# A change to a kernel

A Trainium2 kernel in Tile. Each change is traced through the code before it is run; then its result is given, and at the end why.

## The inputs

From the reference program:

~~~python
D_MODEL = 2048
BATCH = 1
SEQ = 256
DEPTH = 2
NORM_EPS = 1e-6
MLSTM_HEADS = 8
MLSTM_DQK = D_MODEL // 16
MLSTM_DV = D_MODEL // 8
MLSTM_CHUNK = 64
SSD_D_INNER = D_MODEL
SSD_HEADDIM = 64
SSD_HEADS = SSD_D_INNER // SSD_HEADDIM
SSD_STATE = 128
SSD_GROUPS = 8
SSD_CONV = 4
SSD_CHUNK = 128
ATTN_HEADS = 16
ATTN_HEAD_DIM = D_MODEL // ATTN_HEADS
MOBA_BLOCK = 256
MOBA_TOPK = 3
MOBA_Q_CHUNK = 16
ROPE_THETA = 10000.0
D_FF = (8 * D_MODEL + 3 * 256 - 1) // (3 * 256) * 256
MLSTM_QK_W = MLSTM_HEADS * MLSTM_DQK
MLSTM_V_W = MLSTM_HEADS * MLSTM_DV
SSD_BC_W = SSD_GROUPS * SSD_STATE
SSD_XBC_W = SSD_D_INNER + 2 * SSD_BC_W
IN_SPLITS = (MLSTM_QK_W, MLSTM_QK_W, MLSTM_V_W, MLSTM_V_W, MLSTM_HEADS, MLSTM_HEADS,
             SSD_D_INNER, SSD_XBC_W, SSD_HEADS)
IN_COLS = sum(IN_SPLITS)
MIX_W = MLSTM_V_W + SSD_D_INNER
kernel_name = 'hybrid_mlstm_ssd_moba_block'
~~~

The reference program's inputs, by name, type and shape:

~~~text
x: float32 [1, 256, 2048]
l0_norm_mix: float32 [2048]
l0_w_in: float32 [2048, 12336]
l0_mlstm_gate_bias: float32 [16]
l0_mlstm_norm: float32 [2048]
l0_ssd_conv_w: float32 [4, 4096]
l0_ssd_conv_b: float32 [4096]
l0_ssd_dt_bias: float32 [32]
l0_ssd_a_log: float32 [32]
l0_ssd_d: float32 [32]
l0_ssd_norm: float32 [2048]
l0_w_out: float32 [4096, 2048]
l0_norm_ffn: float32 [2048]
l0_ffn_gate: float32 [2048, 5632]
l0_ffn_up: float32 [2048, 5632]
l0_ffn_down: float32 [5632, 2048]
l1_norm_mix: float32 [2048]
l1_w_qkv: float32 [2048, 6144]
l1_w_o: float32 [2048, 2048]
l1_norm_ffn: float32 [2048]
l1_ffn_gate: float32 [2048, 5632]
l1_ffn_up: float32 [2048, 5632]
l1_ffn_down: float32 [5632, 2048]
final_norm: float32 [2048]
~~~

## The kernel

This version passes the check below. Parts that the changes do not touch are left out, as marked.

~~~python
from contextlib import ExitStack, nullcontext
import numpy as np
import concourse.bass as bass
import concourse.tile as tile
from concourse import mybir
from concourse._compat import with_exitstack
F32 = mybir.dt.float32
F32R = mybir.dt.float32r
AF = mybir.ActivationFunctionType
OP = mybir.AluOpType
AX = mybir.AxisListType
PSUM = bass.MemoryType.PSUM
DRAM = bass.MemoryType.DRAM
P = 128
T = 256
NT = T // P
D = 2048
KD = D // P
DFF = 5632
STRIP = 512
KC = 2
EPS = 1e-6
NEG = -1e30
MH, MDK, MDV = 8, 128, 256
SH, SHD, SG = 32, 64, 8
AH, AHD = 16, 128
C_Q, C_K, C_V, C_O, C_I, C_F, C_Z, C_X, C_B, C_C, C_DT = (
    0, 1024, 2048, 4096, 6144, 6152, 6160, 8208, 10256, 11280, 12304)
WT = 2
PLAN_X = "PSPSPSPP"
PLAN_X4 = "PSPSSPSP"
PLAN_LATE = "PPPSPSPP"
PLAN_O = "PPPPPSPP"
PLAN_SEAM = "PPPPSPSP"
PLAN_H = {4: ("PSPSPSPP", "PSPSPSPP"), 3: ("PSPSPP", "PSPSPP")}
PLAN_H_LATE = "PPSPSP"
STAGING = tuple({tag: 1} for tag in "raw1 raw2 wh1 wh2 wl1 raw0 wh0 wl0 wl2".split())
MIXER = ({"raw": 4, "wh": 3, "wl": 3}, {"cb": 1}, {"rows": 3}, {"hm": 2}, {"gap": 192}, {"ba": 4}, {"cols": 2}, {"wide": 2}, {"rb": 1})
JOIN = ({"rawx": 1}, {"gap": 256}, {"blk": 2})
FFN = ({"rawx": 1}, {"skh": 3}, {"blk": 4}, {"pre": 1})
ATTN = ({"blk": 4}, {"qk": 4}, {"v": 2}, {"rope": 1, "mask": 1}, {"rb": 1})
def _host_constants():
    idx = np.arange(P)
    ident = np.eye(P, dtype=np.float32)
    tri = np.where(idx[None, :] >= idx[:, None], 0.0, NEG).astype(np.float32)
    upto = np.ascontiguousarray(tri.T)
    mask_ls = np.concatenate([upto, np.zeros((P, P), np.float32), upto], axis=1)
    half = AHD // 2
    expo = -np.arange(half, dtype=np.float32) / np.float32(half)
    inv = np.power(10000.0, expo.astype(np.float64)).astype(np.float32)
    ang = (np.arange(T, dtype=np.float32)[None, :] * inv[:, None]).astype(np.float64)
    cos, sin = np.cos(ang).astype(np.float32), np.sin(ang).astype(np.float32)
    rope = np.concatenate([np.concatenate([cos, cos]), np.concatenate([-sin, sin])], axis=1)
    return {"ident": ident, "mask_sl": tri, "mask_ls": mask_ls, "rope": rope}
@with_exitstack
def hybrid_trunk(ctx: ExitStack, tc: tile.TileContext, a: dict, out: bass.AP):
    nc = tc.nc
    pad = ctx.enter_context(tc.tile_pool(name="pad", bufs=1))
    pad.tile([P, 32], F32, name="pad")
    res = ctx.enter_context(tc.tile_pool(name="res", bufs=6))
    cst = ctx.enter_context(tc.tile_pool(name="cst", bufs=1))
    sml = ctx.enter_context(tc.tile_pool(name="sml", bufs=2))
    pad2 = ctx.enter_context(tc.tile_pool(name="pad2", bufs=1))
    pad2.tile([P, 56], F32, name="pad2")
    tmp = ctx.enter_context(tc.tile_pool(name="tmp", bufs=9))
    psm = ctx.enter_context(tc.tile_pool(name="psm", bufs=1, space=PSUM))
    drp = ctx.enter_context(tc.tile_pool(name="drp", bufs=1, space=DRAM))
    x_in = a["x"][0]
    out2 = out[0]
    stage = {"guards": [], "pools": []}
    staging = []
    def open_pool(name, pools):
        for i, tags in enumerate(pools):
            guard = tc.tile_pool(name=f"{name}{i}", bufs=1, reuse_waits="tile")
            pool = guard.__enter__()
            if "gap" in tags:
                pool.tile([P, tags["gap"] // 4], F32, name="gap")
            yield guard, pool, tags
    def close_stage():
        for guard in reversed(stage["guards"]):
            guard.__exit__(None, None, None)
        stage["guards"], stage["pools"] = [], []
    def open_stage(name, pools):
        close_stage()
        for guard, pool, tags in open_pool(name, pools):
            stage["guards"].append(guard)
            stage["pools"].append((pool, tags))
        stage["spare"] = any("rawx" in tags for tags in pools)
    def open_staging():
        close_stage()
        for guard, pool, tags in open_pool("st", STAGING):
            ctx.callback(guard.__exit__, None, None, None)
            staging.append((pool, tags))
    def held_tile(tag, shape, name, dt=F32):
        for pool, tags in stage["pools"] + staging:
            if tag in tags:
                return pool.tile(shape, dt, tag=tag, name=name, bufs=tags[tag])
        raise KeyError(tag)
    def unit(kind, shape, name, dt=F32):
        if not staging:
            return held_tile(kind, shape, name, dt)
        if kind == "raw" and stage["spare"]:
            turn["spare"] = turn.get("spare", -1) + 1
            if turn["spare"] % 4 == 3:
                return held_tile("rawx", shape, name, dt)
        turn[kind] = turn.get(kind, -1) + 1
        return held_tile(f"{kind}{turn[kind] % 3}", shape, name, dt)
    def blk(shape, name, dt=F32):
        return held_tile("blk", shape, name, dt)
    def slot_a(shape, name, dt=F32):
        return held_tile("ba", shape, name, dt)
    def slot_b(shape, name, dt=F32):
        return held_tile("rows", shape, name, dt)
    def wide(shape, name, dt=F32):
        return held_tile("wide", shape, name, dt)
    def long(shape, name, dt=F32):
        return res.tile(shape, dt, tag="res", name=name)
    def t2(shape, name, dt=F32):
        return tmp.tile(shape, dt, tag="tmp", name=name)
    def small(shape, name, dt=F32):
        return res.tile(shape, dt, tag="small", name=name, bufs=PLAN_X.count("S"))
    turn = {"acc": 0, "aux": 0}
    ring = {"aux": (6, 7)}
    def bank(i, name):
        return psm.tile([P, 512], F32, tag=f"b{i}", name=name)
    def two_banks(i, name):
        return psm.tile([P, 2, 512], F32, tag=f"q{i}", name=name)
    def acc_banks(name):
        turn["acc"] += 1
        i = (turn["acc"] - 1) % 3
        if i == 2:
            return [bank(4, name), bank(5, name)]
        both = two_banks(i, name)
        return [both[:, 0, :], both[:, 1, :]]
    def aux_bank(name):
        turn["aux"] += 1
        return bank(ring["aux"][(turn["aux"] - 1) % len(ring["aux"])], name)
    open_stage("m", MIXER)
    ones = cst.tile([P, P], F32, name="ones")
# ... lines 140 to 142 left out
    def keep_busy(n):
        for _ in range(n):
            tc.keep_in_program_order(nc.tensor.matmul(idle[:, :P], ones, ones, start=True, stop=True))
# ... lines 146 to 150 left out
    def load_x(k, n=2):
        i = k % (KD // 2)
        nc.sync.dma_start(xraw[2 * k // KD][:, i:i + n, :], by_k[:, k:k + n, :])
    pv = cst.tile([P, P], F32, name="pv")
    table = sml.tile([P, 1], F32, tag="rs", name="table")
    nc.scalar.activation(table, ones[:, :1], AF.Copy, scale=ones[:, :1])
    col1 = lambda v: v.rearrange("(a b) -> a b", b=1)
    alog = cst.tile([64, 1], F32, name="alog")
    nc.gpsimd.memset(alog, 0.0)
    ident_r = cst.tile([P, P], F32R, name="ident_r")
    ident = ident_r.bitcast(F32)
    G_MIX0, G_FFN0, G_MIX1, G_FFN1, G_ML, G_SS, G_CB = 0, 16, 32, 48, 64, 80, 96
    mhalf = cst.tile([P, 16], F32, name="mhalf")
    nc.gpsimd.memset(mhalf, -0.5)
    def rsqrt_mean(dst, src, n):
        m = sml.tile([P, 16], F32, tag="rs", name="rs")
        w = src.shape[-1]
        nc.vector.tensor_scalar(m[:, :w], src, 1.0 / n, EPS, op0=OP.mult, op1=OP.add)
        nc.gpsimd.tensor_tensor(dst, m[:, :w], mhalf[:, :w], op=OP.pow)
    def split(h, l, src, gain=None):
        if gain is None:
            return nc.scalar.copy(h, src), nc.vector.tensor_sub(l, src, h.bitcast(F32))
        return (nc.scalar.activation(h, src, AF.Copy, scale=gain),
                nc.vector.scalar_tensor_tensor(l, src, gain, h.bitcast(F32), op0=OP.mult, op1=OP.subtract))
# ... lines 175 to 177 left out
    def later(wait, name, fn, *args):
        pending.append((clock[0] + wait, len(pending), name, fn, args))
    def run_until(keep):
        while pending:
            nxt = min(pending, key=lambda p: p[:2])
            if keep(nxt):
                break
            pending.remove(nxt)
            nxt[3](*nxt[4])
    def tick():
        clock[0] += 1
        run_until(lambda p: held[0] or p[0] > clock[0])
    def need(name):
        if any(q[2] == name for q in pending):
            assert not held[0], name
            run_until(lambda p: not any(q[2] == name for q in pending))
    class KT:
        def __init__(self, name, n, home=blk):
            self.name, self.blocks, self.home, self.sums = name, [None] * (n // 4), home, {}
        def block(self, b):
            if self.blocks[b] is None:
                self.blocks[b] = self.home([P, 4, 2, T], f"{self.name}{b}", F32R)
            return self.blocks[b]
        def parts(self, k):
            need((self.name, k // 4))
            b = self.block(k // 4)
            return b[:, k % 4, 0, :], b[:, k % 4, 1, :]
        def both(self, k):
            need((self.name, k // 4))
            return self.block(k // 4)[:, k % 4, :, :].rearrange("p a b -> p (a b)")
    def transpose_split(kt, b, src, gcol, half):
        pt = aux_bank("p_tr")
        for j in range(2):
            for t in range(NT):
                c = (2 * half + j) * P
                to = pt[:, j * T + t * P:j * T + (t + 1) * P]
                if src[t].dtype == F32R:
                    nc.tensor.transpose(to.bitcast(F32R), src[t][:, c:c + P], ident_r)
                else:
                    nc.tensor.transpose(to, src[t][:, c:c + P], ident)
        with tc.high_priority(offset=1200 if kt.name in ("x1", "x2", "x3") else 0):
            turned(kt, b, pt.rearrange("p (a b) -> p a b", a=2), gcol, half)
    def turned(kt, b, pair, gcol, half):
        blk_ = kt.block(b)
        ks = slice(2 * half, 2 * half + 2)
        summed = 2 * b + half in kt.sums
# ... lines 224 to 240 left out
    def activation_sums(a, gains):
# ... lines 242 to 250 left out
            sk = held_tile("skh", [P, 4, 2, P], "skh", F32R)
        split(sk[:, :, 0, :], sk[:, :, 1, :], sf)
        return sk
    def sums_of(kt, j, gains=True):
        need((kt.name, j // 2))
        pair = kt.block(j // 2)[:, 2 * (j % 2):2 * (j % 2) + 2, :, :]
        xg = t2([P, 2, T], "xg")
        nc.vector.tensor_add(xg, pair[:, :, 0, :].bitcast(F32), pair[:, :, 1, :].bitcast(F32))
        kt.sums[j] = activation_sums(xg, gains)
    def transpose_later(kt, b, src, gcol, wait, step=1):
        for half in range(2):
            later(wait + half * step, (kt.name, b), transpose_split, kt, b, src, gcol, half)
    def row_norm(name, ss4):
        ss = sml.tile([P, NT], F32, tag="ss", name="ss" + name)
        nc.vector.tensor_reduce(ss, ss4, axis=AX.X, op=OP.add)
        r = cst.tile([P, NT], F32, name="r" + name)
        rsqrt_mean(r, ss, D)
        pb = aux_bank("p_rb")
        for t in range(NT):
            dg = t2([P, P], "dg")
            nc.vector.tensor_scalar(dg, ident, r[:, t:t + 1], None, op0=OP.mult)
            nc.tensor.matmul(pb[:, t * P:(t + 1) * P], ones, dg, start=True, stop=True)
        rb = held_tile("rb", [P, T], "rb" + name)
        nc.scalar.copy(rb, pb[:, :T])
        return r, rb
    def chunks(w, col, nk, lead=None):
        n = 4 if staging else KC
        for k in range(0, nk, KC):
            if k % n == 0:
                raw = unit("raw", [P, n, STRIP], "raw")
                wh = unit("wh", [P, n, STRIP], "wh", F32R)
                wl = unit("wl", [P, n, STRIP], "wl", F32R)
            rows = w[k * P:(k + KC) * P, col:col + STRIP].rearrange("(a p) f -> p a f", p=P)
            ks = slice(k % n, k % n + KC)
            if k == 0 and lead is not None:
                for i, eng in enumerate((nc.scalar, nc.sync)):
                    eng.dma_start(raw[:, i, :], rows[:, i, :])
                with tc.high_priority(offset=2000):
                    for i in range(KC):
                        with tc.issue_after(cast.ins) if i else nullcontext():
                            xh, xl = lead(i)
                        with tc.issue_after(xh.ins):
                            cast = nc.scalar.copy(wh[:, i, :], raw[:, i, :])
                with tc.high_priority(offset=800), tc.issue_after(xl.ins):
                    for i in range(KC):
                        nc.vector.tensor_sub(wl[:, i, :], raw[:, i, :], wh[:, i, :].bitcast(F32))
            else:
                nc.sync.dma_start(raw[:, ks, :], rows)
                with tc.high_priority(offset=800):
                    nc.scalar.copy(wh[:, ks, :], raw[:, ks, :])
                    nc.vector.tensor_sub(wl[:, ks, :], raw[:, ks, :], wh[:, ks, :].bitcast(F32))
            yield k, wh[:, ks, :], wl[:, ks, :]
    def lin_w(w, col, kt, nk, ready=None, lead=None):
        banks = acc_banks("acc_w") + acc_banks("acc_w")
        for k0, wh, wl in chunks(w, col, nk, lead):
            if ready is not None:
                ready(k0, None)
            def high(f, kk):
                return nc.tensor.matmul(banks[f], wh[:, kk, f * P:(f + 1) * P], kt.both(k0 + kk), start=k0 + kk == 0,
                                        stop=False, skip_group_check=True)
            def low(f, kk):
                nc.tensor.matmul(banks[f][:, :T], wl[:, kk, f * P:(f + 1) * P], kt.parts(k0 + kk)[0], start=False,
                                 stop=k0 + kk == nk - 1, skip_group_check=True)
            each = [(f, kk) for f in range(4) for kk in range(KC)]
            if k0 + KC < nk:
                for f, kk in sorted(each, key=lambda e: e[1]) if ready is not None and k0 == 0 else each:
                    last = high(f, kk)
                if ready is not None:
                    ready(k0 + 1, last)
                for f, kk in each:
                    low(f, kk)
            else:
                for f, kk in each:
                    high(f, kk)
                    low(f, kk)
            tick()
        return banks
    def lin_a(w, col, kt, nk):
        banks = acc_banks("acc_a")
        for k0, wh, wl in chunks(w, col, nk):
            for t in range(NT):
                ts = slice(t * P, (t + 1) * P)
                for kk in range(KC):
                    xh, xl = kt.parts(k0 + kk)
                    nc.tensor.matmul(banks[t], xh[:, ts], wh[:, kk, :], start=k0 + kk == 0, stop=False)
                    nc.tensor.matmul(banks[t], xh[:, ts], wl[:, kk, :], start=False, stop=False)
                    nc.tensor.matmul(banks[t], xl[:, ts], wh[:, kk, :], start=False, stop=k0 + kk == nk - 1)
            tick()
        return banks
    def lin_sum(bank, dst):
        one = nc.scalar.copy(dst, bank[:, T:])
        return one, nc.vector.tensor_add(dst, bank[:, :T], dst)
    def lin_scaled(bank, dst, rb):
        s = t2([P, T], "ls")
        lin_sum(bank, s)
        nc.vector.tensor_mul(dst, s, rb)
    def weights(src, row, summed):
        shape = [P, 4, STRIP]
        raw = unit("raw", shape, "raw")
        for i, (w, col) in enumerate(src):
            nc.sync.dma_start(raw[:, 2 * i:2 * i + 2, :],
                              w[row:row + 2 * P, col:col + STRIP].rearrange("(a p) f -> p a f", p=P))
        def parts(of, cuts):
            h = unit("wh", shape, "wh", F32R)
            l = unit("wl", shape, "wl", F32R)
            for c in cuts:
                nc.scalar.copy(h[:, c, :], of[:, c, :])
            for c in cuts:
                nc.vector.tensor_sub(l[:, c, :], of[:, c, :], h[:, c, :].bitcast(F32))
            return h, l
        with tc.high_priority(offset=800):
            if not summed:
                return parts(raw, (slice(0, 2), slice(2, 4)))
            sums = unit("raw", shape, "sums")
            nc.vector.tensor_sub(sums[:, 0:2, :], raw[:, 2:4, :], raw[:, 3:0:-2, :])
            nc.vector.tensor_sub(sums[:, 2, :], raw[:, 2, :], sums[:, 1, :])
            first = parts(raw, (slice(0, 3),))
            nc.vector.tensor_sub(sums[:, 3, :], raw[:, 0, :], sums[:, 2, :])
            return first + parts(sums, (slice(0, 2), slice(2, 4)))
    halved = slice(0, STRIP // 2), slice(STRIP // 2, STRIP)
    def block(src, kt, row, nk, plan, after_sums=None, lead=1, pairs=None, ahead=()):
        n = nk // 2
        pairs = list(pairs[:plan.count("S")]) if pairs else [j for j in range(n) if plan[j] == "S"]
        rest = [j for j in range(n) if j not in pairs]
        order = [(pairs if kind == "S" else rest).pop(0) for kind in plan]
        F = [None] * 4
        both = [None] * 2
        pre = None
        E = {}
        def add(dst, a, b, start, stop):
            (ah, al), (bh, bl) = a, b
            nc.tensor.matmul(dst, ah, bh, start=start, stop=False)
            nc.tensor.matmul(dst, ah, bl, start=False, stop=False)
            nc.tensor.matmul(dst, al, bh, start=False, stop=stop)
        first_s, last_s = plan.find("S"), plan.rfind("S")
        joint = "pre" in [tag for _, tags in stage["pools"] for tag in tags] and not turn.get("gains")
        joined = None
        turn["aux"] = 0
        group = []
        for i_, j in enumerate(order):
            for when, fn, *args in ahead:
                if when == i_:
                    fn(*args)
            for i in range(i_, min(i_ + 3, n)):
                if plan[i] == "S" and order[i] not in kt.sums:
                    sums_of(kt, order[i])
            if plan[i_] == "S":
                held[0] = True
                wh, wl, sh, sl = weights(src, row + 2 * j * P, True)
                tok = lambda k, t: tuple(x[:, t * P:(t + 1) * P] for x in kt.parts(k))
                k2, k1 = 2 * j, 2 * j + 1
                a11, a12, a22 = tok(k1, 0), tok(k2, 0), tok(k2, 1)
                sk = kt.sums[j]
                s1, s2, s3, s4 = [(sk[:, i, 0, :], sk[:, i, 1, :]) for i in range(4)]
                b21, b11, b22 = [(wh[:, i, :], wl[:, i, :]) for i in range(3)]
                t3, t1, t2_, t4 = [(sh[:, i, :], sl[:, i, :]) for i in range(4)]
                prod = {1: (a11, b11), 2: (a12, b21), 3: (s4, b22), 4: (a22, t4),
                        5: (s1, t1), 6: (s2, t2_), 7: (s3, t3)}
                for p in (2, 3, 1, 7, 5, 6, 4):
                    if p in (2, 3, 4):
                        i = p - 2
                        add(F[i], *prod[p], start=False, stop=False)
                    else:
                        if p not in E:
                            E[p] = bank({1: 4, 7: 5, 5: 6, 6: 7}[p], "acc_e")
                        add(E[p], *prod[p], start=i_ == first_s, stop=i_ == last_s)
                if i_ == last_s:
                    if joint:
                        four = held_tile("pre", [P, 4, STRIP], "pre")
                        pre = [four[:, i, :] for i in range(4)]
                        joined = [four[:, 2 * t:2 * t + 2, :] for t in range(NT)]
# ... lines 422 to 425 left out
                    with tc.high_priority(offset=1600 if lead == 1 else 400):
# ... lines 427 to 434 left out
                        if after_sums is not None:
                            after_sums(pre, joined)
            else:
                group.append((j, weights(src, row + 2 * j * P, False)))
                if len(group) < lead and i_ < n - 1 and n - i_ <= lead:
                    continue
                for i in range(4):
                    t, s = divmod(i, 2)
                    first = F[i] is None
                    if first:
                        if s == 0:
                            both[t] = two_banks(t, "acc_f")
                        F[i] = both[t][:, s, :]
                    for cut in halved if len(group) == lead == 2 and i == 3 else (slice(0, STRIP),):
                        for jj, (wh, wl) in group:
                            for kk in range(2):
                                xh, xl = kt.parts(2 * jj + kk)
                                ts = slice(t * P, (t + 1) * P)
                                add(F[i][:, cut], (xh[:, ts], xl[:, ts]), (wh[:, 2 * s + kk, cut], wl[:, 2 * s + kk, cut]),
                                    start=first and jj == group[0][0] and kk == 0,
                                    stop=jj == order[-1] and kk == 1 and cut.stop == STRIP)
                group = []
            tick()
            if i_ == last_s:
                held[0] = False
        return F, pre, both, joined
    def sumsq(acc, src, j=None):
        j = t2([P, src.shape[-1]], "sq") if j is None else j
        nc.scalar.activation(j, src, AF.Square, accum_out=acc)
    w_in = a["l0_w_in"]
    xt0 = KT("xa", KD, long)
    ss0 = cst.tile([P, NT, 4], F32, name="ss0")
    def split_x(j, x):
        return split(xt0.block(j // 4)[:, j % 4, 0, :], xt0.block(j // 4)[:, j % 4, 1, :], x, first_x[:, j:j + 1])
    def first_pair(j):
        return split_x(j, first_x[:, KD + j * T:KD + (j + 1) * T])
    def input_ready(k, last):
        if k % 2 == 0 and k < KD:
            if k + 2 < KD:
                load_x(k + 2)
            for j in range(max(k, KC), k + 2):
                with tc.high_priority(offset=750):
                    split_x(j, xraw[2 * k // KD][:, j % (KD // 2), :])
# ... lines 478 to 484 left out
    gbias = cst.tile([96, 1], F32, name="gbias")
    nc.gpsimd.memset(gbias, 0.0)
    d_bc = cst.tile([P, SH], F32, name="d_bc")
    dsrc = a["l0_ssd_d"]
    mask_sl = cst.tile([P, P], F32, name="mask_sl")
# ... lines 490 to 503 left out
    convw = cst.tile([P, P], F32, name="convw")
    convb = cst.tile([P, 32], F32, name="convb")
    sgn = cst.tile([64, 1], F32, name="sgn")
    nc.gpsimd.memset(sgn[0:32], -1.0)
    nc.gpsimd.memset(sgn[32:64], 1.0)
    lam = cst.tile([64, 1], F32, name="lam")
    for dst, c0, s in ((qT, C_Q, 1), (kT, C_K, 0), (kT, C_K, 1)):
# ... lines 511 to 522 left out
        if s == 0:
# ... lines 524 to 529 left out
            rh0 = cst.tile([P, NT], F32, name="rh0")
# ... lines 531 to 537 left out
    wgh = held_tile("cb", [P, KD, 96], "wgh", F32R)
# ... lines 539 to 543 left out
        xh, xl = xt0.parts(k)
# ... lines 545 to 586 left out
    scr = drp.tile([SH + MH, T], F32, name="scr")
    nc.gpsimd.dma_start(scr[0:MH], cum[0:8])
    nc.gpsimd.dma_start(scr[MH:MH + SH], cum[32:64])
    cols = held_tile("cols", [P, NT, P], "cols")
    ncols = held_tile("cols", [P, NT, P], "ncols")
    def turn_cols():
        pc = aux_bank("p_cols")
        for t in range(NT):
            nc.tensor.transpose(pc[:, t * P:(t + 1) * P], colsrc[:, t * P:(t + 1) * P], ident)
        nc.vector.tensor_copy(cols, pc[:, :T].rearrange("p (a b) -> p a b", a=NT))
        nc.vector.tensor_scalar(ncols, cols, -1.0, None, op0=OP.mult)
    later(4, "cols", turn_cols)
    CU, CCS, CDT, CEM = 0, 32, 64, 96
    W3 = T + P
    def decay_rows(first, home):
        rb = home([P, 4, W3], "rows4")
        for lo, l0, n in ((0, 0, T), (T, P, P)):
            nc.gpsimd.dma_start(rb[:, :, lo:lo + n],
                                bass.AP(tensor=scr.tensor, offset=scr.offset + first * T + l0,
                                        ap=[[0, P], [T, 4], [1, n]]))
        return rb
    def masked(rb):
        for lo in (0, T):
            nc.vector.tensor_add(rb[:, :, lo:lo + P], rb[:, :, lo:lo + P],
                                 mask_sl[:, None, :].to_broadcast([P, 4, P]))
    def decay(row, bias):
        e = t2([P, W3], "dec")
        nc.scalar.activation(e[:, :T], row[:, :T], AF.Exp, bias=bias[0])
        nc.scalar.activation(e[:, T:], row[:, T:], AF.Exp, bias=bias[1])
        return e
    v = [slot_a([P, MH, MDV + 8], f"v{t}")[:, :, :MDV + 1] for t in range(NT)]
    hm = [held_tile("hm", [P, MH, MDV + 1], f"hm{t}") for t in range(NT)]
    summed = lambda plan: {j: None for j in range(len(plan)) if plan[j] == "S"}
    mixed = KT("mx", KD, slot_a)
    mrows = {}
    def v_strip(s):
        banks = lin_a(w_in, C_V + s * STRIP, xt0, KD)
        for t in range(NT):
            nc.gpsimd.memset(v[t][:, 2 * s:2 * s + 2, MDV:MDV + 1], 1.0)
            nc.scalar.activation(v[t][:, 2 * s:2 * s + 2, :MDV], banks[t].rearrange("p (a b) -> p a b", a=2),
                                 AF.Copy, scale=r0_[:, t:t + 1])
        if s % 2 == 0:
            mrows[0] = decay_rows(4 * (s // 2), slot_b)
            later(2, ("hm", s), masked, mrows[0])
        for i in range(2):
            later(2 + 2 * i, ("hm", s), mlstm_head, 2 * s + i, mrows[0])
        later(5, ("hm", s), mlstm_norm, s)
    def mlstm_head(h, rows4):
        e = decay(rows4[:, h % 4, :], [cols[:, t, CU + h:CU + h + 1] for t in range(NT)])
        ps = aux_bank("p_s")
        nc.tensor.matmul(ps[:, :T], kT[:, h, :P], qT[:, h, :], start=True, stop=True)
        nc.tensor.matmul(ps[:, T:W3], kT[:, h, P:], qT[:, h, P:], start=True, stop=True)
        nc.vector.scalar_tensor_tensor(e, ps[:, :W3], MDK ** -0.5, e, op0=OP.mult, op1=OP.mult)
        later(1, ("hm", h // 2), mlstm_out, h, e)
    def mlstm_out(h, e):
        for t in range(NT):
            pn = aux_bank("p_num")
            for st in range(t + 1):
                lo = st * T + (t - st) * P
                nc.tensor.matmul(pn[:, :MDV + 1], e[:, lo:lo + P], v[st][:, h, :], start=st == 0, stop=st == t)
            nc.scalar.copy(hm[t][:, h, :], pn[:, :MDV + 1])
    def mlstm_norm(s):
        hs = slice(2 * s, 2 * s + 2)
        for t in range(NT):
            nq = hm[t][:, hs, MDV]
            den2 = sml.tile([P, 2], F32, tag="den2", name="den2")
# ... lines 653 to 655 left out
            ssm = sml.tile([P, 2], F32, tag="ssm", name="ssm")
# ... lines 657 to 660 left out
            rr = sml.tile([P, 2], F32, tag="rr", name="rrm")
# ... lines 662 to 666 left out
    def o_strip(s):
        banks = lin_a(w_in, C_O + s * STRIP, xt0, KD)
        need(("hm", s))
        g = []
        for t in range(NT):
            th = t2([P, 2, MDV], "tho")
            nc.scalar.activation(th, banks[t].rearrange("p (a b) -> p a b", a=2), AF.Tanh, scale=rh0[:, t:t + 1])
            nc.vector.scalar_tensor_tensor(th, th, 1.0, hm[t][:, 2 * s:2 * s + 2, :MDV], op0=OP.add, op1=OP.mult)
            g.append(th.rearrange("p a b -> p (a b)"))
        transpose_later(mixed, s, g, G_ML, WT)
# ... lines 677 to 695 left out
    cb, y = [], []
    def b_strip(s):
        if s == 0:
            bct["b"] = wide([P, SG, T], "bT")
        conv_strip(2048 + s * STRIP, bct["b"][:, 4 * s:4 * s + 4, :])
    def c_strip(s):
        if s == 0:
            bct["c"] = wide([P, SG, T], "cT")
        conv_strip(3072 + s * STRIP, bct["c"][:, 4 * s:4 * s + 4, :])
        cb.append(held_tile("cb" if s else "ba", [P, 4, W3], f"cb{s}"))
        for g in range(4):
            later(1 + g, "cb", cb_group, s, g)
    def cb_group(s, g):
        bT, cT = bct["b"], bct["c"]
        g += 4 * s
        pcb = aux_bank("p_cb")
        nc.tensor.matmul(pcb[:, :T], bT[:, g, :P], cT[:, g, :], start=True, stop=True)
        nc.tensor.matmul(pcb[:, T:W3], bT[:, g, P:], cT[:, g, P:], start=True, stop=True)
        nc.scalar.copy(cb[s][:, g % 4, :], pcb[:, :W3])
    def x_strip(s):
        if s == 0:
            y.extend(wide([P, D], f"y{t}") for t in range(NT))
        xsT = small([P, 4, T], "xsT")
        conv_strip(s * STRIP, xsT)
        for t in range(NT):
            later(1 + t, ("y", s), ssd_turn, s, t, xsT)
        for half in range(2):
            later(2 + 4 * half, ("y", s), ssd_half, s, half)
    def ssd_turn(s, t, xsT):
        px = aux_bank("p_xs")
        for j in range(4):
            nc.tensor.transpose(px[:, j * P:(j + 1) * P], xsT[:, j, t * P:(t + 1) * P], ident)
        nc.scalar.copy(y[t][:, s * STRIP:(s + 1) * STRIP], px)
    def ssd_half(s, half):
        need("cb")
        h0 = 8 * s + 4 * half
        srows = decay_rows(MH + h0, slot_b)
        masked(srows)
        pe = [e_head(h0 + hh, srows[:, hh, :]) for hh in range(2)]
        later(1, ("y", s), ssd_more, s, h0, srows, pe)
    def e_head(h, row):
        g = h // 4
        e = decay(row, [ncols[:, t, CCS + h:CCS + h + 1] for t in range(NT)])
        for t, sl in ((0, slice(0, T)), (1, slice(T, W3))):
            nc.vector.scalar_tensor_tensor(e[:, sl], e[:, sl], cols[:, t, CDT + h:CDT + h + 1],
                                           cb[g // 4][:, g % 4, sl], op0=OP.mult, op1=OP.mult)
        return e
    def ssd_more(s, h0, srows, pe):
        pe = pe + [e_head(h0 + hh, srows[:, hh, :]) for hh in range(2, 4)]
        later(1, ("y", s), ssd_out, s, h0, pe)
    def ssd_out(s, h0, pe):
        py = aux_bank("p_y")
# ... lines 748 to 761 left out
    for st in "B0 V0 B1 V1 C0 V2 C1 X0 V3 X1 O0 X2 O1 X3 O2 O3".split():
# ... lines 763 to 768 left out
    def col_norm(name, ss4):
        ss = sml.tile([P, NT], F32, tag="ss", name="ss" + name)
        nc.vector.tensor_reduce(ss, ss4, axis=AX.X, op=OP.add)
        r = cst.tile([P, NT], F32, name="r" + name)
        rsqrt_mean(r, ss, D)
        return r
    def add_blocks(w, kt, row, nk, plans, finish=None, begin=None, whole=None, pairs=None, ahead=((), ())):
        for q in range(2):
            c0 = 2 * q * STRIP
            dst = [xr_[t][:, c0 + n_ * STRIP:c0 + (n_ + 1) * STRIP] for t in range(NT) for n_ in range(2)]
            wide_dst = [xr_[t][:, c0:c0 + 2 * STRIP].rearrange("p (a b) -> p a b", a=2) for t in range(NT)]
            def add_all(what, joined):
                for d, x in zip(dst, what) if joined is None else zip(wide_dst, joined):
                    nc.vector.tensor_add(d, d, x)
# ... lines 783 to 804 left out
    def normed_later(name, gcol, waits=((2, 1), (2, 1), (1, 0), (2, 0))):
        nx = KT("x" + name, KD, long)
        nx.sums = summed(PLAN_X)
        ss = cst.tile([P, NT, 4], F32, name="ss" + name)
        def finish(s):
            cs = slice(s * STRIP, (s + 1) * STRIP)
            transpose_later(nx, s, [xr_[t][:, cs] for t in range(NT)], gcol, *waits[s])
            for t in range(NT):
                sumsq(ss[:, t, s:s + 1], xr_[t][:, cs])
        return nx, ss, finish
    for b in range(4):
        mixed.block(b)
    open_staging()
    open_stage("z", JOIN)
    ring["aux"] = (6, 7, 4, 5)
    xt0.sums = {}
    def gate_pieces(q):
        return [(t, n, y[t][:, (2 * q + n) * STRIP:(2 * q + n + 1) * STRIP]) for n in range(2) for t in range(NT)]
    def scale_gated(q):
        ssg = cst.tile([P, 8], F32, tag="ssg", name="ssg")
        rr = cst.tile([P, 8], F32, tag="rrg", name="rrg")
        halves = [piece[:, i * 256:i * 256 + 256] for _, _, piece in gate_pieces(q) for i in range(2)]
        for half in range(2):
            hs = slice(4 * half, 4 * half + 4)
            for i in range(hs.start, hs.stop):
                sumsq(ssg[:, i:i + 1], halves[i])
            rsqrt_mean(rr[:, hs], ssg[:, hs], 256)
        for i in range(8):
            nc.scalar.activation(halves[i], halves[i], AF.Copy, scale=rr[:, i:i + 1])
    for q in range(2):
        F, pre, _, _ = block(tuple((w_in, C_Z + (2 * q + n) * STRIP) for n in range(2)), xt0, 0, KD, PLAN_X if q else PLAN_LATE,
                       ahead=((5, scale_gated, 0),) if q else ((4, sums_of, xt0, 1),))
# ... lines 837 to 847 left out
    def turn_gated(s, *wait):
        transpose_later(gated, s, [y[t][:, s * STRIP:(s + 1) * STRIP] for t in range(NT)], G_SS, *wait)
# ... lines 850 to 858 left out
    r1 = col_norm("1", ss1)
    def ffn(xt, r, wg_, wu_, wd, name, finish, begin=None, whole=None):
        def hidden(hT, i, s, plan, copied):
            more = plan == PLAN_X4
# ... lines 863 to 878 left out
        first = 0
# ... lines 880 to 892 left out
    def rope_norm():
        norm2["r"], rb = row_norm("2", ss2)
        nc.vector.tensor_mul(rope, rope, rb[:, None, :].to_broadcast([P, 2, T]))
    later(6, "rope", rope_norm)
    w_qkv = a["l1_w_qkv"]
    def rope_strip(col, name):
        banks = lin_w(w_qkv, col, xt2, KD)
        need("rope")
        dst = held_tile("qk", [P, 4, T], name)
        for b in range(2):
# ... lines 903 to 905 left out
            d2 = dst[:, 2 * b:2 * b + 2, :]
            nc.vector.tensor_mul(d2, src, rope[:, 0:1, :].to_broadcast([P, 2, T]))
            sw = t2([P, 2, T], "sw")
            nc.scalar.copy(sw[0:64], src[64:128])
            nc.scalar.copy(sw[64:128], src[0:64])
            nc.vector.tensor_mul(sw, sw, rope[:, 1:2, :].to_broadcast([P, 2, T]))
            nc.vector.tensor_add(d2, d2, sw)
        return dst
    open_stage("a", ATTN)
    rope = held_tile("rope", [P, 2, T], "rope")
    nc.scalar.dma_start(rope, a["rope"].rearrange("p (a b) -> p a b", a=2))
    mask_ls = held_tile("mask", [P, P], "mask_ls")
    nc.scalar.dma_start(mask_ls, a["mask_ls"][:, :P])
    oT = KT("o", KD)
    scale = AHD ** -0.5
    parts = (slice(0, P), slice(P, W3))
    def attend(g, hh, q, k, vv):
        ps = aux_bank("p_qk")
        nc.tensor.matmul(ps[:, :P], q[:, hh, :P], k[:, hh, :P], start=True, stop=True)
        nc.tensor.matmul(ps[:, P:W3], q[:, hh, P:], k[:, hh, :], start=True, stop=True)
        pr_ = t2([P, W3], "prob")
        three = lambda x: x.rearrange("p (a b) -> p a b", a=3)
        nc.vector.tensor_add(three(pr_)[:, 0:3:2, :], three(ps[:, :W3])[:, 0:3:2, :], mask_ls[:, None, :].to_broadcast([P, 2, P]))
        nc.vector.tensor_copy(pr_[:, P:T], ps[:, P:T])
        mx = sml.tile([P, 4], F32, tag="mxs", name="mxs")
        for i in range(2):
            nc.vector.tensor_reduce(mx[:, i:i + 1], pr_[:, parts[i]], axis=AX.X, op=OP.max)
        nc.vector.tensor_scalar(mx[:, 0:2], mx[:, 0:2], -scale, None, op0=OP.mult)
        for i in range(2):
            nc.scalar.activation(pr_[:, parts[i]], pr_[:, parts[i]], AF.Exp, bias=mx[:, i:i + 1], scale=scale,
                                 accum_out=mx[:, 2 + i:3 + i])
        later(1 if g == 3 else 2, ("o", g), attend_norm, g, hh, vv, pr_, mx)
    def attend_norm(g, hh, vv, pr_, mx):
        rs = sml.tile([P, 2], F32, tag="rsx", name="rsx")
        nc.vector.reciprocal(rs, mx[:, 2:4])
        for i in range(2):
            nc.scalar.activation(pr_[:, parts[i]], pr_[:, parts[i]], AF.Copy, scale=rs[:, i:i + 1])
        later(1 if g == 3 else 2, ("o", g), attend_turn, g, hh, vv, pr_)
    def attend_turn(g, hh, vv, pr_):
        pt = aux_bank("p_pt")
        for j in range(3):
            nc.tensor.transpose(pt[:, j * P:(j + 1) * P], pr_[:, j * P:(j + 1) * P], ident)
        pT = t2([P, W3], "pT")
        nc.scalar.copy(pT, pt[:, :W3])
        later(1 if g == 3 else 2, ("o", g), attend_out, g, hh, vv, pT)
    def attend_out(g, hh, vv, pT):
        po = aux_bank("p_o")
        hs = slice(hh * AHD, (hh + 1) * AHD)
        nc.tensor.matmul(po[:, :T], vv[:, 0, hs], pT[:, :T], start=True, stop=False)
        nc.tensor.matmul(po[:, P:T], vv[:, 1, hs], pT[:, T:], start=False, stop=True)
        ob = oT.block(g)
        split(ob[:, hh, 0, :], ob[:, hh, 1, :], po[:, :T])
    vv = []
    for q in range(2):
        F, pre, _, _ = block(tuple((w_qkv, 2 * D + (2 * q + n) * STRIP) for n in range(2)), xt2, 0, KD, PLAN_X if q else PLAN_LATE)
# ... lines 961 to 981 left out
    def begin_ffn1(s):
        if s == 0:
            turn["gains"] = held_tile("pre", [P, 4, STRIP], "gf")
        gain[s] = turn["gains"][:, s, :]
        fsrc = a["final_norm"]
        nc.scalar.dma_start(gain[s], bass.AP(tensor=fsrc.tensor, offset=fsrc.offset + s * STRIP, ap=[[0, P], [1, STRIP]]))
    ssf = [cst.tile([P, 4 + t], F32, name=f"ssf{t}") for t in range(NT)]
    def finish_ffn1(s, tiles=range(NT), n=0, cut=slice(0, STRIP)):
        cs = slice(s * STRIP, (s + 1) * STRIP)
        for t in (tiles if s < 2 else (tiles,)):
            sumsq(ssf[t][:, s + n:s + n + 1], xr_[t][:, s * STRIP + cut.start:s * STRIP + cut.stop])
            if s < 3:
                nc.vector.tensor_mul(xr_[t][:, cs], xr_[t][:, cs], gain[s])
    def store(eng, t, s, n=1):
        cs = slice(s * STRIP, (s + n) * STRIP)
        eng.dma_start(out2[t * P:(t + 1) * P, cs], xr_[t][:, cs])
    def output(t):
        part = sml.tile([P, 1], F32, tag="ss_f", name="ss_f")
        nc.vector.tensor_reduce(part, ssf[t][:, 0:3 + t], axis=AX.X, op=OP.add)
        nc.vector.tensor_scalar(part, part, 1.0 / D, EPS, op0=OP.mult, op1=OP.add)
        m = sml.tile([P, 1], F32, tag="m_f", name="m_f")
        nc.vector.tensor_scalar(m, ssf[t][:, 3 + t:4 + t], 1.0 / D, part, op0=OP.mult, op1=OP.add)
        rf = sml.tile([P, 1], F32, tag="rf", name="rf")
# ... lines 1005 to 1015 left out
_INS = ['x', 'l0_norm_mix', 'l0_w_in', 'l0_mlstm_gate_bias', 'l0_mlstm_norm', 'l0_ssd_conv_w', 'l0_ssd_conv_b',
# ... lines 1017 to 1019 left out
_CONSTS = _host_constants()
_LAID = ('l0_norm_mix', 'l0_norm_ffn', 'l1_norm_mix', 'l1_norm_ffn', 'l0_mlstm_norm', 'l0_ssd_norm', 'l0_ssd_conv_b',
         'l0_ssd_conv_w')
def _layouts(inputs):
    i = {n: np.asarray(v) for n, v in inputs.items()}
    by_row = lambda v: v.reshape(-1, P)
    w = i["l0_w_in"]
    gates = np.zeros((D, 96), np.float32)
    for lo, c0, n in ((0, C_F, 8), (32, C_DT, 32), (64, C_I, 8)):
        gates[:, lo:lo + n] = w[:, c0:c0 + n]
    x = i["x"][0].T.reshape(KD, P, T).transpose(1, 0, 2).reshape(P, KD * T)
    return {"x_by_feature": np.concatenate([by_row(i["l0_norm_mix"]).T, x], axis=1),
            "columns": np.concatenate([by_row(i[n]) for n in _LAID[:7]]).T,
            "conv_w_columns": by_row(i["l0_ssd_conv_w"]).T,
            "gate_w": gates.reshape(KD, P, 96).transpose(1, 0, 2).reshape(P, KD * 96)}
def kernel(**inputs):
# ... lines 1036 to 1039 left out
    for name, v in [(n, inputs[n]) for n in _INS if n not in _LAID] + list(_CONSTS.items()) + list(_layouts(inputs).items()):
        v = np.ascontiguousarray(v)
        arrays[f"in_{name}"] = v
        args[name] = nc.dram_tensor(f"in_{name}", v.shape, mybir.dt.from_np(v.dtype), kind="ExternalInput").ap()
    out = nc.dram_tensor("out_0", (1, T, D), F32, kind="ExternalOutput").ap()
# ... lines 1045 to 1049 left out
~~~

## The check

Each version is built for the chip and then run in the instruction-level simulator with its race detector on. The run must end, and the outputs must be finite and agree with the reference within bounds. A version can fail by a data race, a semaphore race, a deadlock, NaN or inf, wrong values, a read of memory that it has not written, or a refusal by the build. The simulator fills memory that was never written with NaN and refuses most reads of bytes that still belong to an earlier tile. Tile gives a tile its slot at its first write; tiles of one tag take their slots in the order in which the code first writes them, while other ready work may be reordered; a deadlock over slots is found when the kernel is built.

## Change 1, to the kernel above

~~~diff
--- before.py
+++ after.py
@@ -34,11 +34,16 @@
 PLAN_SEAM = "PPPPSPSP"
 PLAN_H = {4: ("PSPSPSPP", "PSPSPSPP"), 3: ("PSPSPP", "PSPSPP")}
 PLAN_H_LATE = "PPSPSP"
-STAGING = tuple({tag: 1} for tag in "raw1 raw2 wh1 wh2 wl1 raw0 wh0 wl0 wl2".split())
-MIXER = ({"raw": 4, "wh": 3, "wl": 3}, {"cb": 1}, {"rows": 3}, {"hm": 2}, {"gap": 192}, {"ba": 4}, {"cols": 2}, {"wide": 2}, {"rb": 1})
-JOIN = ({"rawx": 1}, {"gap": 256}, {"blk": 2})
-FFN = ({"rawx": 1}, {"skh": 3}, {"blk": 4}, {"pre": 1})
-ATTN = ({"blk": 4}, {"qk": 4}, {"v": 2}, {"rope": 1, "mask": 1}, {"rb": 1})
+ARENA, ARENA_END = 92672, 174848
+UNIT = 4 * STRIP * 4
+MIXER = ({"ba": 4}, {"cols": 2}, {"wide": 2}, {"rb": 1})
+JOIN = ({"blk": 2},)
+FFN = ({"skh": 3}, {"blk": 4}, {"pre": 1})
+ATTN = ({"blk": 3}, {"qk": 4}, {"v": 2}, {"rope": 1, "mask": 1}, {"rb": 1})
+CHUNKS = {"raw": range(6), "wh": range(6, 10)}
+UNITS = {"raw": (5, 7, 0, 1, 4, 9), "wh": (6, 2, 3, 8)}
+SPARE = 9
+PLACES = {"cb": (40960,), "rows": (47104, 53248, 59392), "hm": (65536, 73760)}
 def _host_constants():
     idx = np.arange(P)
     ident = np.eye(P, dtype=np.float32)
@@ -63,18 +68,23 @@
     pad2 = ctx.enter_context(tc.tile_pool(name="pad2", bufs=1))
     pad2.tile([P, 56], F32, name="pad2")
     tmp = ctx.enter_context(tc.tile_pool(name="tmp", bufs=9))
+    arena = ctx.enter_context(tc.tile_pool(name="arena", bufs=1))
+    arena.tile([P, (ARENA_END - ARENA) // 4], F32, name="arena")
     psm = ctx.enter_context(tc.tile_pool(name="psm", bufs=1, space=PSUM))
     drp = ctx.enter_context(tc.tile_pool(name="drp", bufs=1, space=DRAM))
     x_in = a["x"][0]
     out2 = out[0]
     stage = {"guards": [], "pools": []}
-    staging = []
+    placed = {}
+    def place(name, offset, shape, dt=F32):
+        key = (name, offset, tuple(shape), dt)
+        if key not in placed:
+            placed[key] = nc.alloc_sbuf_tensor_at(f"{name}_at{offset}_{len(placed)}", list(shape), dt, offset=ARENA + offset).ap()
+        return placed[key]
     def open_pool(name, pools):
         for i, tags in enumerate(pools):
             guard = tc.tile_pool(name=f"{name}{i}", bufs=1, reuse_waits="tile")
             pool = guard.__enter__()
-            if "gap" in tags:
-                pool.tile([P, tags["gap"] // 4], F32, name="gap")
             yield guard, pool, tags
     def close_stage():
         for guard in reversed(stage["guards"]):
@@ -85,26 +95,29 @@
         for guard, pool, tags in open_pool(name, pools):
             stage["guards"].append(guard)
             stage["pools"].append((pool, tags))
-        stage["spare"] = any("rawx" in tags for tags in pools)
-    def open_staging():
-        close_stage()
-        for guard, pool, tags in open_pool("st", STAGING):
-            ctx.callback(guard.__exit__, None, None, None)
-            staging.append((pool, tags))
+        rings["small"] = name == "m"
+        rings["spare"] = name in ("z", "f", "g")
     def held_tile(tag, shape, name, dt=F32):
-        for pool, tags in stage["pools"] + staging:
+        if tag in PLACES:
+            turn[tag] = turn.get(tag, -1) + 1
+            return place(tag, PLACES[tag][turn[tag] % len(PLACES[tag])], shape, dt)
+        for pool, tags in stage["pools"]:
             if tag in tags:
                 return pool.tile(shape, dt, tag=tag, name=name, bufs=tags[tag])
         raise KeyError(tag)
-    def unit(kind, shape, name, dt=F32):
-        if not staging:
-            return held_tile(kind, shape, name, dt)
-        if kind == "raw" and stage["spare"]:
-            turn["spare"] = turn.get("spare", -1) + 1
-            if turn["spare"] % 4 == 3:
-                return held_tile("rawx", shape, name, dt)
-        turn[kind] = turn.get(kind, -1) + 1
-        return held_tile(f"{kind}{turn[kind] % 3}", shape, name, dt)
+    rings = {"small": True, "spare": False}
+    for kind in CHUNKS:
+        rings[kind, True], rings[kind, False] = list(CHUNKS[kind]), list(UNITS[kind])
+    class Unit:
+        def __init__(self, kind):
+            ring = rings[kind, rings["small"]]
+            i = next(i for i in ring if rings["small"] or rings["spare"] or i != SPARE)
+            ring.remove(i)
+            ring.append(i)
+            self.kind, self.at = kind, i * (UNIT // 2 if rings["small"] else UNIT)
+        def part(self, cut, dt):
+            lo, hi = cut.start, cut.stop
+            return place(self.kind, self.at + lo * STRIP * 4, [P, hi - lo, STRIP], dt)
     def blk(shape, name, dt=F32):
         return held_tile("blk", shape, name, dt)
     def slot_a(shape, name, dt=F32):
@@ -274,14 +287,13 @@
         nc.scalar.copy(rb, pb[:, :T])
         return r, rb
     def chunks(w, col, nk, lead=None):
-        n = 4 if staging else KC
+        n = KC if rings["small"] else 4
         for k in range(0, nk, KC):
             if k % n == 0:
-                raw = unit("raw", [P, n, STRIP], "raw")
-                wh = unit("wh", [P, n, STRIP], "wh", F32R)
-                wl = unit("wl", [P, n, STRIP], "wl", F32R)
+                raw_u, wh_u = Unit("raw"), Unit("wh")
             rows = w[k * P:(k + KC) * P, col:col + STRIP].rearrange("(a p) f -> p a f", p=P)
             ks = slice(k % n, k % n + KC)
+            raw, wl, wh = raw_u.part(ks, F32), raw_u.part(ks, F32R), wh_u.part(ks, F32R)
             if k == 0 and lead is not None:
                 for i, eng in enumerate((nc.scalar, nc.sync)):
                     eng.dma_start(raw[:, i, :], rows[:, i, :])
@@ -295,11 +307,11 @@
                     for i in range(KC):
                         nc.vector.tensor_sub(wl[:, i, :], raw[:, i, :], wh[:, i, :].bitcast(F32))
             else:
-                nc.sync.dma_start(raw[:, ks, :], rows)
+                nc.sync.dma_start(raw, rows)
                 with tc.high_priority(offset=800):
-                    nc.scalar.copy(wh[:, ks, :], raw[:, ks, :])
-                    nc.vector.tensor_sub(wl[:, ks, :], raw[:, ks, :], wh[:, ks, :].bitcast(F32))
-            yield k, wh[:, ks, :], wl[:, ks, :]
+                    nc.scalar.copy(wh, raw)
+                    nc.vector.tensor_sub(wl, raw, wh.bitcast(F32))
+            yield k, wh, wl
     def lin_w(w, col, kt, nk, ready=None, lead=None):
         banks = acc_banks("acc_w") + acc_banks("acc_w")
         for k0, wh, wl in chunks(w, col, nk, lead):
@@ -345,28 +357,30 @@
         lin_sum(bank, s)
         nc.vector.tensor_mul(dst, s, rb)
     def weights(src, row, summed):
-        shape = [P, 4, STRIP]
-        raw = unit("raw", shape, "raw")
+        raw = Unit("raw")
         for i, (w, col) in enumerate(src):
-            nc.sync.dma_start(raw[:, 2 * i:2 * i + 2, :],
+            nc.sync.dma_start(raw.part(slice(2 * i, 2 * i + 2), F32),
                               w[row:row + 2 * P, col:col + STRIP].rearrange("(a p) f -> p a f", p=P))
         def parts(of, cuts):
-            h = unit("wh", shape, "wh", F32R)
-            l = unit("wl", shape, "wl", F32R)
+            wh = Unit("wh")
+            got = {}
             for c in cuts:
-                nc.scalar.copy(h[:, c, :], of[:, c, :])
+                nc.scalar.copy(wh.part(c, F32R), of.part(c, F32))
             for c in cuts:
-                nc.vector.tensor_sub(l[:, c, :], of[:, c, :], h[:, c, :].bitcast(F32))
-            return h, l
+                h, l = wh.part(c, F32R), of.part(c, F32R)
+                nc.vector.tensor_sub(l, of.part(c, F32), h.bitcast(F32))
+                for i in range(c.start, c.stop):
+                    got[i] = h[:, i - c.start, :], l[:, i - c.start, :]
+            return got
         with tc.high_priority(offset=800):
             if not summed:
                 return parts(raw, (slice(0, 2), slice(2, 4)))
-            sums = unit("raw", shape, "sums")
-            nc.vector.tensor_sub(sums[:, 0:2, :], raw[:, 2:4, :], raw[:, 3:0:-2, :])
-            nc.vector.tensor_sub(sums[:, 2, :], raw[:, 2, :], sums[:, 1, :])
-            first = parts(raw, (slice(0, 3),))
-            nc.vector.tensor_sub(sums[:, 3, :], raw[:, 0, :], sums[:, 2, :])
-            return first + parts(sums, (slice(0, 2), slice(2, 4)))
+            sums = Unit("raw")
+            b, two, t4 = raw.part(slice(0, 4), F32), sums.part(slice(0, 2), F32), sums.part(slice(2, 4), F32)
+            nc.vector.tensor_sub(two, b[:, 2:4, :], b[:, 3:0:-2, :])
+            nc.vector.tensor_sub(t4[:, 0, :], b[:, 2, :], two[:, 1, :])
+            nc.vector.tensor_sub(t4[:, 1, :], b[:, 0, :], t4[:, 0, :])
+            return parts(raw, (slice(0, 3),)), parts(sums, (slice(0, 2), slice(2, 4)))
     halved = slice(0, STRIP // 2), slice(STRIP // 2, STRIP)
     def block(src, kt, row, nk, plan, after_sums=None, lead=1, pairs=None, ahead=()):
         n = nk // 2
@@ -396,14 +410,14 @@
                     sums_of(kt, order[i])
             if plan[i_] == "S":
                 held[0] = True
-                wh, wl, sh, sl = weights(src, row + 2 * j * P, True)
+                own, made = weights(src, row + 2 * j * P, True)
                 tok = lambda k, t: tuple(x[:, t * P:(t + 1) * P] for x in kt.parts(k))
                 k2, k1 = 2 * j, 2 * j + 1
                 a11, a12, a22 = tok(k1, 0), tok(k2, 0), tok(k2, 1)
                 sk = kt.sums[j]
                 s1, s2, s3, s4 = [(sk[:, i, 0, :], sk[:, i, 1, :]) for i in range(4)]
-                b21, b11, b22 = [(wh[:, i, :], wl[:, i, :]) for i in range(3)]
-                t3, t1, t2_, t4 = [(sh[:, i, :], sl[:, i, :]) for i in range(4)]
+                b21, b11, b22 = [own[i] for i in range(3)]
+                t3, t1, t2_, t4 = [made[i] for i in range(4)]
                 prod = {1: (a11, b11), 2: (a12, b21), 3: (s4, b22), 4: (a22, t4),
                         5: (s1, t1), 6: (s2, t2_), 7: (s3, t3)}
                 for p in (2, 3, 1, 7, 5, 6, 4):
@@ -446,11 +460,11 @@
                             both[t] = two_banks(t, "acc_f")
                         F[i] = both[t][:, s, :]
                     for cut in halved if len(group) == lead == 2 and i == 3 else (slice(0, STRIP),):
-                        for jj, (wh, wl) in group:
+                        for jj, w in group:
                             for kk in range(2):
                                 xh, xl = kt.parts(2 * jj + kk)
                                 ts = slice(t * P, (t + 1) * P)
-                                add(F[i][:, cut], (xh[:, ts], xl[:, ts]), (wh[:, 2 * s + kk, cut], wl[:, 2 * s + kk, cut]),
+                                add(F[i][:, cut], (xh[:, ts], xl[:, ts]), tuple(part[:, cut] for part in w[2 * s + kk]),
                                     start=first and jj == group[0][0] and kk == 0,
                                     stop=jj == order[-1] and kk == 1 and cut.stop == STRIP)
                 group = []
@@ -814,7 +828,6 @@
         return nx, ss, finish
     for b in range(4):
         mixed.block(b)
-    open_staging()
     open_stage("z", JOIN)
     ring["aux"] = (6, 7, 4, 5)
     xt0.sums = {}
@@ -916,7 +929,7 @@
     nc.scalar.dma_start(rope, a["rope"].rearrange("p (a b) -> p a b", a=2))
     mask_ls = held_tile("mask", [P, P], "mask_ls")
     nc.scalar.dma_start(mask_ls, a["mask_ls"][:, :P])
-    oT = KT("o", KD)
+    oT = KT("o", KD, lambda shape, name, dt: place("o", SPARE * UNIT, shape, dt) if name == "o0" else blk(shape, name, dt))
     scale = AHD ** -0.5
     parts = (slice(0, P), slice(P, W3))
     def attend(g, hh, q, k, vv):
~~~

### Trace

1. Hunks in order.
- Constants: `STAGING` and the tags raw/wh/wl/cb/rows/hm/rawx/gap leave the pools; `ARENA`, `UNIT` = 8192 B, `CHUNKS`, `UNITS`, `SPARE`, `PLACES` arrive; ATTN `blk` goes 4 to 3.
- New pool `arena`, one tile of 82176 B per partition, after `tmp`.
- `place`: `nc.alloc_sbuf_tensor_at(..., offset=ARENA + offset)`, cached by name, offset, shape, dtype.
- `open_stage` sets `rings["small"]`, `rings["spare"]`; `held_tile` sends cb, rows, hm to `place`; class `Unit` replaces `unit`.
- `chunks`: `wl` becomes an F32R tensor on the bytes of `raw`.
- `weights`: low parts in place; the `t4[:, 1, :]` subtraction moves before `parts`; dict returns.
- `block`: indexing of those dicts; PSUM banks unchanged.
- `open_staging()` removed.
- `oT` block `o0` placed at `SPARE * UNIT`.

2. Do the placed ranges fit the arena? Size 174848 − 92672 = 82176.
- Small ring: ten halves of 4096 B, 0..40960; raw 0..24576, wh 24576..40960.
- cb at 40960: `wgh` is 16·96·4 = 6144, `cb1` is 4·384·4 = 6144; end 47104.
- rows: 6144 each at 47104, 53248, 59392; end 65536. `decay_rows` asks 4·384·4 = 6144.
- hm: 8·257·4 = 8224; 65536..73760 and 73760..81984, under 82176.
- Large units: 0..9, end 81920. `o0` is 4·2·256·4 = 8192, so 73728..81920.
Within the mixer stage no two ranges overlap. Another `rows` user, `wgl`, is in a left-out line.

3. Does the `arena` tile sit at 92672? Printed pools before it: `pad` 128; `res` 6·8192 plus `small` 3·4096 = 61440; `pad2` 224; `tmp` 9·2048 = 18432. Sum 80224. With a 16384 B scratch below, the sum is 96608, already above 92672; without it 12448 B remain for `cst` and `sml`. Printed `cst` tiles: six of 512 B (`ones`, `pv`, `ident_r`, `mask_sl`, `convw`, and the small ones roughly counted as one). The total is not formed here, and the origin of `offset` is not printed. The pads suggest a layout tuned by hand; the match stays open. A mismatch would put placed tensors on live pool tiles. The `arena` tile is never written, as with `pad`, and whether it holds space is a matter of the builder.

4. Space. The old mixer pools for raw/wh/wl, cb, rows, hm, gap held 40960 + 6144 + 18432 + 16448 + 192 = 82176, exactly the arena. The old staging plus `rawx` and `gap` 256 held 9·8192 + 8192 + 256 = 82176 as well. In ATTN, old: 73728 + 4·8192 = 106496; new: 82176 + 3·8192 = 106752, a growth of 256 B. Above 174848: ATTN needs 24576 + 16384 + 8192 + 2048 + 512 + 1024 = 52736 if a `v` tile is 4096 B, ending at 227584 against 229376; this fits only if `ARENA` is an absolute address, which the scratch would then lie inside. This corrects step 3: with the scratch, 96608 exceeds 92672 by 3936, so one size assumption (the scratch of 16384, `small` three slots of 4096, `tmp` 2048) or the origin differs. The exact equality of 82176 with the old pools supports that `ARENA` was read off the old layout; the printed lines do not prove it.

5. In-place low part in `chunks`. `nc.scalar.copy(wh, raw)` reads raw; `nc.vector.tensor_sub(wl, raw, wh.bitcast(F32))` reads `wh`, so it follows the copy through `wh`, then overwrites the raw bytes element for element. Both inputs start at partition 0. The overlap is exact, and `tensor_tensor` has no two-port mode (the Trainium skill, "VectorE: DVE Perf Modes"), so the split-port hazard does not arise. In the `lead` branch `raw[:, i, :]` indexes a [P, 2, 512] part, in range.

6. Reuse of a raw unit. Small ring, trips k = 0, 2, ..., 10 take halves 0..5; k = 12 returns to half 0. `nc.sync.dma_start(raw, rows)` writes the F32 tensor at offset 0. The last readers of those bytes are the `low` matmuls of k = 0, which read the F32R tensor `wl`, a different name from `place`, since `dt` is in the key. Before the change `wl` was a pool tile on bytes of its own, and its slot release ordered the reuse of those bytes. Now the DMA's same-name edges reach the ScalarE copy and the VectorE subtraction of k = 0, but not those matmuls. Question: what orders the DMA after the TensorE reads of `wl`? No printed line does. The order exists only if Tile tracks raw tensors by address. If it tracks by name, the DMA of k = 12 may land while k = 0 matmuls are reading, a write-after-read race in the first strip.

7. The same dependence recurs. In summed `weights`, the DMAs write parts `slice(0,2)` and `slice(2,4)`, while `b = raw.part(slice(0, 4), F32)` and `of.part(slice(0,3))` are further names on those bytes, never written under those names. At the change from mixer to JOIN, unit 5 (40960..49152) covers cb and rows, unit 7 (57344..65536) covers rows, units 8 and 9 cover hm. `o0` follows the last FFN raw use of unit 9. Each of these needs address tracking. The whole scheme stands or falls on this single property.

8. Ring lifetimes, assuming address tracking, where program order fixes values. Large raw ring: (5,7,0,1,4,9), five entries when `spare` is false. An S step takes two raw and two wh units and consumes them in the same step. A P step takes one each; `group` holds up to `lead` of them, 2 in the printed case, against four wh and five raw units. No unit returns while unread. In `chunks` with n = 4, `ks` 0:2 and 2:4 use halves of one unit. Raw and wh sets are disjoint. In stage "a" `i != SPARE` keeps unit 9 for `o0`; o1..o3 fill the 3 `blk` slots. The output projection reads `oT` before "g" opens, as far as printed; those lines are left out.

9. Placed cb, rows, hm no longer wait for release; a later write replaces earlier data. cb: `wgh`, then `cb1` at C1, after the gate matmuls. rows: `mrows[0]` from V0 serves V1 heads, done a few ticks into C0; V2's rows take one slot, X0's two `srows` take the other two, V3's heads run at ticks 2 to 5 of V3, and the next `srows` comes in X1. The ring of three holds. X3's deferred work: `o_strip` and later ticks drain it within O2.

10. Moved subtraction. `t4[:, 1, :] = b[:, 0, :] − t4[:, 0, :]` must read raw row 0 before the in-place low part overwrites it; it now precedes `parts(raw, ...)` in program order. `own` has keys 0..2, `made` 0..3, P steps 0..3, matching the uses.

11. Weighing. Arithmetic, ring depth and sizes close. Two items stay open: the hard-coded `ARENA`, and ordering between differently named tensors on the same bytes, plus possible builder objection to F32 and F32R writers at one address. The riskiest access is the DMA of step 6; no printed line closes it. Fixed-address tensors lose the pool release waits, and the first reuse of a raw half comes at k = 12 of the first strip, before the unwritten-name reads of step 7. Address tracking in Tile would make the version pass. The forecast leans narrowly to the race.

Verdict before the run: it fails with a data race (chance of passing: 42 in 100).

### Result

The version read memory that it had not written, or went out of bounds.

~~~text
RuntimeError: Attempt to read data for sbuf tensor raw_at8192_40_4497 (id: 302) accessed memory that's potentially conflicting with
  - raw_at8192_6_184 (line 82, id: 25)
  - raw_at12288_9_212 (line 82, id: 29)
~~~

## Why change 1 failed

Another version passed the same check. Against the failing version:

~~~diff
--- before.py
+++ after.py
@@ -358,29 +358,32 @@
         nc.vector.tensor_mul(dst, s, rb)
     def weights(src, row, summed):
         raw = Unit("raw")
+        pairs = slice(0, 2), slice(2, 4)
+        whole = raw.part(slice(0, 4), F32) if summed else None
         for i, (w, col) in enumerate(src):
-            nc.sync.dma_start(raw.part(slice(2 * i, 2 * i + 2), F32),
+            nc.sync.dma_start(whole[:, pairs[i], :] if summed else raw.part(pairs[i], F32),
                               w[row:row + 2 * P, col:col + STRIP].rearrange("(a p) f -> p a f", p=P))
-        def parts(of, cuts):
+        def parts(of, *cuts):
             wh = Unit("wh")
             got = {}
-            for c in cuts:
-                nc.scalar.copy(wh.part(c, F32R), of.part(c, F32))
-            for c in cuts:
+            w = [of.part(c, F32) if len(cuts) == 2 else whole[:, c, :] for c in cuts]
+            for x, c in zip(w, cuts):
+                nc.scalar.copy(wh.part(c, F32R), x)
+            for x, c in zip(w, cuts):
                 h, l = wh.part(c, F32R), of.part(c, F32R)
-                nc.vector.tensor_sub(l, of.part(c, F32), h.bitcast(F32))
+                nc.vector.tensor_sub(l, x, h.bitcast(F32))
                 for i in range(c.start, c.stop):
                     got[i] = h[:, i - c.start, :], l[:, i - c.start, :]
             return got
         with tc.high_priority(offset=800):
             if not summed:
-                return parts(raw, (slice(0, 2), slice(2, 4)))
+                return parts(raw, *pairs)
             sums = Unit("raw")
-            b, two, t4 = raw.part(slice(0, 4), F32), sums.part(slice(0, 2), F32), sums.part(slice(2, 4), F32)
-            nc.vector.tensor_sub(two, b[:, 2:4, :], b[:, 3:0:-2, :])
-            nc.vector.tensor_sub(t4[:, 0, :], b[:, 2, :], two[:, 1, :])
-            nc.vector.tensor_sub(t4[:, 1, :], b[:, 0, :], t4[:, 0, :])
-            return parts(raw, (slice(0, 3),)), parts(sums, (slice(0, 2), slice(2, 4)))
+            t31, t24 = (sums.part(c, F32) for c in pairs)
+            nc.vector.tensor_sub(t31, whole[:, 2:4, :], whole[:, 3:0:-2, :])
+            nc.vector.tensor_sub(t24[:, 0, :], whole[:, 2, :], t31[:, 1, :])
+            nc.vector.tensor_sub(t24[:, 1, :], whole[:, 0, :], t24[:, 0, :])
+            return parts(raw, slice(0, 3)), parts(sums, *pairs)
     halved = slice(0, STRIP // 2), slice(STRIP // 2, STRIP)
     def block(src, kt, row, nk, plan, after_sums=None, lead=1, pairs=None, ahead=()):
         n = nk // 2
~~~

In the summed branch of `weights`, the DMAs write `raw.part(slice(2 * i, 2 * i + 2), F32)`, while `b = raw.part(slice(0, 4), F32)` reads those bytes. `place` keys on shape, so `b` is a separate tensor that nothing writes. The deciding rule is the checker's, shown in the message: a read such as this is refused while the bytes belong to another tensor.

`PLAN_LATE = "PPPSPSPP"` takes raw units 5, 7, 0 for its first three P steps and unit 1 (1·8192 = 8192) for the first S step. The halves at 8192 and 12288 are the cached F32 tensors of the small ring; `chunks` places three tensors per trip, so k = 4 and k = 6 gave indices 6 and 9, the two names in the message. The reader is `of.part(slice(0, 3), F32)` in `parts`: the 40 in its name is the number of tensors placed before it, while `b`, which has the same fault and starts at the same offset, has the index 36.

The repair writes `whole[:, pairs[i], :]` and reads only `whole`, including `whole[:, c, :]` in `parts`. Writer and reader now share one name, as in the pool tile `raw` before the change: a cure. The bytes under `b` are the intended weights, so a chip is harmed only if accesses under different names are left unordered, for example the subtraction ahead of the DMAs.

The trace in hindsight. Step 7 found the fault, "further names on those bytes, never written under those names", then folded it into step 6: "The whole scheme stands or falls on this single property." That assumed ordering was the only test. The check's text separately refuses most reads of bytes belonging to another tile, and the `place` key makes `b` such a reader on every schedule. Step 11 ranked a possible race above this certain refusal because it came earlier, and "Address tracking in Tile would make the version pass" is false. Running the ring for `PLAN_LATE` would have given unit 1 at 8192.

The reuse of step 6 and the hard-coded `ARENA` both remain in the passing version, where the race detector reported nothing and the values agreed, so neither is a fault under the check; no run on a chip is shown. The byte sums of steps 2 to 4 recount correctly; the sixth of step 3's "six of 512 B" is a sum of small tiles, not one tile. Step 9's "V3's heads run at ticks 2 to 5 of V3" is one strip early: `v_strip` calls `later` after `lin_a` has returned, so they run after V3's last tick; `srows` is deferred in the same way, so the order that step 9 concludes stands.

To carry over. When a change replaces pool tiles by fixed-address tensors cached by offset, shape and dtype, check for every read that the last write of those bytes went through the same key. By the check's text most reads under a name that nothing wrote are refused, and on every schedule; such a refusal outranks a race that depends on unseen builder behaviour.
